# A change to a kernel

A Trainium2 kernel in Tile. Each change is traced through the code before it is run; then its result is given, and at the end why.

## The inputs

From the reference program:

~~~python
D_MODEL = 1024
BATCH = 1
SEQ = 256
DEPTH = 2
EPS = 1e-6
HG_HEADS = 4
HG_HEAD_DIM = 128
HG_DIM = HG_HEADS * HG_HEAD_DIM
GLA_HEADS = 4
GLA_DK = 64
GLA_DV = 128
GLA_KDIM = GLA_HEADS * GLA_DK
GLA_VDIM = GLA_HEADS * GLA_DV
GLA_RANK = 16
GLA_TAU = 16.0
LA_CHUNK = 64
NSA_HEADS = 8
NSA_KV_GROUPS = 2
NSA_REP = NSA_HEADS // NSA_KV_GROUPS
NSA_DH = 64
NSA_DIM = NSA_HEADS * NSA_DH
NSA_KV_DIM = NSA_KV_GROUPS * NSA_DH
CMP_STRIDE = 16
CMP_BLK = 2 * CMP_STRIDE
CMP_HID = 128
SLC_BLK = 64
N_SEL = 16
WIN = 512
Q_BLOCK = 128
ROPE_THETA = 500000.0
ROT_DIM = NSA_DH // 4
N_BRANCH = 3
FF_DIM = ((8 * D_MODEL // 3 + 255) // 256) * 256
IN_SPLITS = (HG_DIM, HG_DIM, HG_DIM, HG_DIM,
             GLA_KDIM, GLA_KDIM, GLA_VDIM, GLA_RANK, GLA_VDIM,
             NSA_DIM, NSA_KV_DIM, NSA_KV_DIM, NSA_KV_DIM, NSA_KV_DIM, NSA_KV_DIM, NSA_KV_DIM,
             3 * NSA_HEADS,
             N_BRANCH * D_MODEL)
IN_COLS = sum(IN_SPLITS)
GRID_W = 64
CTX_LEN = 256
def setup_inputs(seed=0):
    out = dict(first_inputs(seed))
    for name, value in second_inputs(seed + 1).items():
        if name != "x":
            out[name + "_2"] = value
    return out
def setup_inputs(seed=0):
    import zlib
    import numpy as np
    out = dict(_drawn_inputs(seed))
    spreads = {}
    factors = {'hg_lb': 3.184,
     'hg_norm_g': 4.668,
     'gla_norm_g': 4.327,
     'cmp_pos_k': 8.0,
     'ctx_2': 3.136,
     'norm1_g_2': 5.924,
     'norm2_g_2': 4.432,
     'pool_b_2': 7.49,
     'pool_ls_2': 7.775,
     'attn_qg_2': 8.0,
     'attn_kg_2': 8.0,
     'moe_brg_2': 8.0,
     'moe_bre_2': 8.0}
    for name, (base, spread) in spreads.items():
        noise = np.random.default_rng([zlib.crc32(name.encode()), seed]).standard_normal(out[name].shape)
        drawn = base * np.exp(spread * noise) if base else spread * noise
        out[name] = __import__('jax').numpy.asarray(drawn.astype(out[name].dtype))
    for name, factor in factors.items():
        out[name] = (out[name] * factor).astype(out[name].dtype)
    return out
~~~

## The kernel

This version passes the check below. Parts that the changes do not touch are left out, as marked.

~~~python
from itertools import chain
import numpy as np
import concourse.bass as bass
import concourse.tile as tile
from concourse import mybir
from concourse.masks import make_identity
F32 = mybir.dt.float32
F32R = mybir.dt.float32r
BF = mybir.dt.bfloat16
I32 = mybir.dt.int32
AF = mybir.ActivationFunctionType
ALU = mybir.AluOpType
AX = mybir.AxisListType
PSUM = bass.MemoryType.PSUM
T = 256
# ... lines 16 to 18 left out
NEG = -float(2.0 ** 100)
# ... lines 20 to 45 left out
def _vec(v):
    return v.reshape(-1, 128).T
# ... lines 48 to 50 left out
def _pack(inp):
    g = {k: np.asarray(v) for k, v in inp.items()}
    o = {}
    o["xT"] = _kt(g["x"][0].T).reshape(128, -1)
# ... lines 55 to 69 left out
    def c1(w):
        return w.reshape(16, 128, 128).transpose(1, 0, 2).reshape(128, -1)
    o["cw1"] = np.stack([np.stack([c1(g["cmp_w1_k"][l]), c1(g["cmp_w1_v"][l])]) for l in range(2)])
    o["cw2"] = np.stack([np.concatenate([g["cmp_w2_k"][l], g["cmp_w2_v"][l]], 1) for l in range(2)])
# ... lines 74 to 76 left out
    def add(name, a):
        nonlocal off
        VOFF[name] = off
        vs.append(a)
        off += a.shape[1]
    for l in range(2):
# ... lines 83 to 88 left out
        for s in "kv":
            add(f"pos{s}_{l}", g[f"cmp_pos_{s}"][l].reshape(16, 128).T)
    add("fin", _vec(g["final_norm_g"]))
    add("cc", np.stack([g["c_2"].reshape(8, 128).T, g["c_ctx_2"].reshape(8, 128).T], 2).reshape(128, 16))
# ... lines 93 to 98 left out
    add("pb", _vec(g["pool_b_2"][0].reshape(-1)))
# ... lines 100 to 104 left out
    o["ctxT"] = _kt(g["ctx_2"][0].T).reshape(128, -1)
# ... lines 106 to 115 left out
    for l in range(2):
        for e in range(16):
            gu2 = np.concatenate([_kt(g["moe_wg_2"][l, e]), _kt(g["moe_wu_2"][l, e])], 2)
            mo.append(np.stack([gu2[:, :4].reshape(128, -1), gu2[:, 4:].reshape(128, -1),
# ... lines 120 to 122 left out
    return {k: np.ascontiguousarray(v) for k, v in o.items()}
def _consts():
# ... lines 125 to 128 left out
    ang = np.arange(T, dtype=f)[:, None] * inv[None]
    cos, sin = np.cos(ang).astype(f), np.sin(ang).astype(f)
    ct = np.ones((128, T), f)
    st = np.zeros((128, T), f)
    R = np.zeros((128, 128), f)
    for h in range(2):
        b = 64 * h
        ct[b:b + 8] = cos.T
        ct[b + 8:b + 16] = cos.T
        st[b:b + 8] = -sin.T
        st[b + 8:b + 16] = sin.T
        for i in range(8):
            R[b + 8 + i, b + i] = 1
            R[b + i, b + 8 + i] = 1
    c["cos"], c["sin"], c["rot"] = ct, st, R
    c["m16"] = ((p[:, None] <= p[None]) & (p[:, None] // 16 == p[None] // 16)).astype(f)
# ... lines 145 to 160 stand in the diff
    rc = np.stack([pos // 64, pos % 64], 1).astype(f)
    ang = rc[..., None] * inv
    cs, sn = np.cos(ang).astype(f), np.sin(ang).astype(f)
    ct = np.zeros((128, 256), f)
    st = np.zeros((128, 256), f)
    R = np.zeros((128, 128), f)
    for h in range(2):
        for ax in range(2):
            b = 64 * h + 32 * ax
            ct[b:b + 16] = cs[:, ax].T
            ct[b + 16:b + 32] = cs[:, ax].T
            st[b:b + 16] = -sn[:, ax].T
            st[b + 16:b + 32] = sn[:, ax].T
# ... lines 174 to 194 left out
    s2 = np.zeros((128, 8), f)
    for j in range(4):
        for cc in range(2):
            s2[32 * j + cc, 2 * j + cc] = 1
    c["s2"] = s2
    def cat(ks):
        off = {}
        s = 0
        for k in ks:
# ... lines 204 to 210 stand in the diff
    return {"c1": cat(b1), "c2": cat(b2), "mk": cat(mk), "cg": cat(cg), "us": cat(["us"]), "pm": cat(["pm"])}
def turns(*its):
    its = list(its)
    while its:
        i = its.pop(0)
        if next(i, its) is not its:
            its.append(i)
            yield
# ... lines 219 to 229 left out
class Prog:
# ... lines 231 to 249 left out
    def pools(self, ctx):
        return lambda name, bufs, **k: ctx.enter_context(self.tc.tile_pool(name=name, bufs=bufs, **k))
    def pools1(self, ctx):
        P = self.pools(ctx)
        self.st2 = P("st2", 3, side="right")
        self.c1 = P("c1", 1, side="right")
# ... lines 256 to 263 left out
        self.c.update(self.consts("c1", self.c1))
        nc, a = self.nc, self.a
        t = self.t1()[:, :128]
        nc.gpsimd.dma_start(t, a["us"])
        nc.vector.tensor_copy(self.usb, t)
        self.rst = self.c1.tile([128, 512], BF, name="rst")
        nc.vector.memset(self.rst, 1.0)
        nc.vector.memset(self.rst.rearrange("p (n b) -> p n b", b=128)[:, :, 0:1], 0.0)
        self.mb = {}
        for k, (s, w) in a["_off"]["mk"].items():
            t = self.t1()[:, :w]
            nc.gpsimd.dma_start(t, a["mk"][:, s:s + w])
            self.mb[k] = self.c1.tile([128, w], BF, name=k + "b")
            nc.vector.tensor_copy(self.mb[k], t)
        self.lb = self.c1.tile([128, 3, 4], F32, name="lbt")
        d = self.lb[:, 2]
        nc.vector.tensor_sub(d, self.v("lb_1", 0, 4), self.v("lb_0", 0, 4))
# ... lines 281 to 297 stand in the diff
        return {n: t[:, s:s + w] for n, (s, w) in self.a["_off"][k].items()}
    def t4(self, dt=F32):
        return self.a4.tile([128, 4, 256], dt, tag="a4", name="a4")
    def tl(self):
        return self.lg.tile([128, 2, 2, 256], F32R, tag="lg", name="lg")
    def t2(self, dt=F32):
        return self.a2.tile([128, 2, 256], dt, tag="a2", name="a2")
    def t1(self, dt=F32):
        return self.a1.tile([128, 256], dt, tag="a1", name="a1")
# ... lines 307 to 309 left out
    def mx(self):
        return self.pmx.tile([128, 512], F32, tag="mx", name="mx")
    def small(self, shape, tag, dt=F32, bufs=None):
        return self.sm.tile(shape, dt, tag=tag, name=tag, **({"bufs": bufs} if bufs else {}))
    def setup(self):
# ... lines 315 to 318 left out
        self.idf = self.const.tile([128, 128], F32, name="idf")
        make_identity(nc, self.idf)
        self.idb = self.const.tile([128, 128], BF, name="idb")
        nc.vector.tensor_copy(self.idb, self.idf)
        self.one = self.const.tile([128, 8, 2], F32, name="one")
# ... lines 324 to 330 left out
        sg = self.small([128, 8, 2], "sg")
        cc = self.v("cc", 0, 16).rearrange("p (k c) -> p k c", c=2)
        nc.scalar.activation(sg, cc, AF.Tanh, scale=0.5)
# ... lines 334 to 338 left out
        self.usb = self.const.tile([128, 128], BF, name="usb")
# ... lines 340 to 351 left out
    def split(self, t, n=1024):
# ... lines 353 to 359 left out
        nc.scalar.activation(hi[:, :n], t, AF.Copy)
# ... lines 361 to 382 left out
    def prod(self, out, get, i0, xs, first=True, last=True):
        nc = self.nc
        n = len(xs)
        for k, (xh, xl) in enumerate(xs):
# ... lines 387 to 390 left out
    def split_act(self, src, hi, lo, scale=1.0):
        nc = self.nc
        nc.scalar.activation(hi, src, AF.Copy, scale=scale)
        if isinstance(scale, float) and scale == 1.0:
            nc.vector.tensor_sub(lo, src, hi)
        else:
            nc.vector.scalar_tensor_tensor(lo, src, scale, hi, op0=ALU.mult, op1=ALU.subtract)
# ... lines 398 to 412 left out
        ps = self.mx()[:, :2]
        sq = []
        for kt in range(KT):
# ... lines 416 to 422 left out
        for m, (kt, s) in enumerate(sq):
# ... lines 424 to 429 left out
    def spread(self, r):
        pb = self.mx()[:, :256]
# ... lines 432 to 437 left out
        ps = yield from self.rms(x, direct)
        yield
        self.nc.vector.tensor_scalar(v, ps, EPS, None, op0=ALU.add)
# ... lines 441 to 459 left out
        ps = self.mx()
        for kt in range(KT):
# ... lines 462 to 465 left out
    def norm_h(self, x, gname):
# ... lines 467 to 469 left out
        for kt in range(KT):
            self.split_act(x[:, kt], hh[:, kt], hl[:, kt], self.v(gname, kt))
        v = self.small([128, 2, 2], "nr")
# ... lines 473 to 477 left out
        nc.scalar.copy(self.r, self.spread(v[:, 0]))
        return [(hh[:, k], hl[:, k]) for k in range(KT)]
    def bc(self, m, n):
        return m.rearrange("p (o t) -> p o t", o=1).to_broadcast([m.shape[0], n, m.shape[1]])
    def pair(self, get, i, h):
        ps = self.mm()
# ... lines 484 to 488 left out
    def drain(self):
        for _ in self.side:
# ... lines 491 to 494 left out
    def finish(self):
        for _ in self.todo:
# ... lines 497 to 499 left out
    def rows(self, hs, h, W, wide):
        nc = self.nc
        ps = [self.mm().rearrange("p a b -> p (a b)")[:, :W] for i in range(2)]
        for hf, (hi, lo) in enumerate(hs):
            for k in range(wide):
                xh, xl = h[hf * wide + k]
                s = slice(k * W, k * W + W)
                for i in range(2):
                    ts = slice(i * 128, i * 128 + 128)
# ... lines 509 to 514 left out
    def values(self, l, c, h, half):
        hs = (z for q in range(2) for z in self.halves(self.a["w_tm"][l, 2 * c + q], 1024))
        pss = self.rows(hs, h, 512, 2)
        V = self.a4.tile([128, 2, 512], F32, tag="a4", name="V")
        for i, ps in enumerate(pss):
            self.nc.scalar.activation(V[:, i], ps, AF.Copy, scale=self.rt[:, half, i:i + 1])
        return V
    def gates(self, l, c, h):
        nc = self.nc
        hs = (z for q in range(2) for z in self.halves(self.a["w_tm"][l, 2 * c + q], 1024))
        pss = self.rows(hs, h, 512, 2)
        G = self.a4.tile([128, 2, 512], F32, tag="a4", name="G")
        for i, ps in enumerate(pss):
            nc.scalar.activation(G[:, i], ps, AF.Tanh, scale=self.rt[:, 1, i:i + 1])
            nc.vector.scalar_tensor_tensor(G[:, i], G[:, i], 1.0, ps, op0=ALU.add, op1=ALU.mult)
        return G
    def mixer(self, l, x):
# ... lines 532 to 534 left out
        qk = [self.t2() for i in range(4)]
        for i, t in enumerate(qk):
            nc.vector.tensor_mul(t, self.pair(fm, 2 * i, h), self.bc(self.r, 2))
        att = []
        self.side = self.nsa_keys(l, qk[0], qk[1], qk[2:], att)
        XF = self.t4()
        for c in range(2):
            nc.vector.tensor_mul(XF[:, 2 * c:2 * c + 2], self.pair(fm, 12 + 2 * c, h), self.bc(self.r, 2))
        Q = self.t4()
        for c in range(2):
            ps = self.pair(fm, 8 + 2 * c, h)
            q = Q[:, 2 * c:2 * c + 2]
            nc.vector.tensor_mul(q, ps, self.bc(self.r, 2))
            t = self.t2()
            nc.scalar.activation(t, q, AF.Tanh, scale=0.5)
            nc.vector.scalar_tensor_tensor(q, t, 1.0, q, op0=ALU.add, op1=ALU.mult)
        gate = {}
        def gates(mp):
            for b in range(3):
                t = self.mg.tile([128, 2, 256], F32, tag="mg", name="mg")
                nc.vector.tensor_mul(t, self.pair(fm, 20 + 6 * mp + 2 * b, h), self.bc(self.r, 2))
                nc.scalar.activation(t, t, AF.Tanh, scale=0.5)
                gate[mp, b] = t
        P = []
# ... lines 559 to 565 stand in the diff
        for k, (xh, xl) in enumerate(h):
            s = slice(k * 48, k * 48 + 48)
            nc.tensor.matmul(ps, hi[:, s], xh, start=k == 0, stop=False)
            nc.tensor.matmul(ps, hi[:, s], xl, start=False, stop=False)
            nc.tensor.matmul(ps, lo[:, s], xh, start=False, stop=k == KT - 1)
        gz = self.c1.tile([64, 256], F32, tag="gz", name="gz")
        nc.vector.tensor_mul(gz[:48], ps, self.r[:48])
        nc.scalar.activation(gz[:24], gz[:24], AF.Tanh, scale=0.5)
        yn, yh, yg = [], [], []
        self.side = chain(self.side, self.nsa_rows(l, att, gz, yn))
# ... lines 576 to 580 left out
        k = self.t2()
        nc.vector.tensor_mul(k, self.pair(fm, 16, h), self.bc(self.r, 2))
        q = self.t2()
        nc.vector.scalar_tensor_tensor(q, self.pair(fm, 18, h), 0.125, self.bc(self.r, 2), op0=ALU.mult, op1=ALU.mult)
        P = []
        self.side = chain(self.side, self.gla(l, q, k, gz, att[4], P))
# ... lines 587 to 592 left out
        ys = yh + yg + yn
        br = self.stream(a["w_br"][l])
        mix = []
        def branch(mp):
            pss = [self.mx().rearrange("p (j t) -> p j t", j=2) for b in range(3)]
            for j in range(2):
                for b in range(3):
                    self.prod(pss[b][:, j], br, (2 * mp + j) * 12 + 4 * b, ys[4 * b:4 * b + 4])
            acc = gate[mp, 0]
            for b in range(3):
                g = gate[mp, b]
                nc.vector.scalar_tensor_tensor(g, g, 1.0, pss[b], op0=ALU.add, op1=ALU.mult)
# ... lines 605 to 607 left out
            self.split_act(acc, m[:, 0], m[:, 1], 0.5)
            for j in range(2):
                mix.append((m[:, 0, j], m[:, 1, j]))
# ... lines 611 to 620 left out
    def level(self, q, k, b, B, nt, scale=1.0):
# ... lines 622 to 626 left out
        r = b[:, :, H - 1:H].to_broadcast([128, n, H])
        res = []
        for w in range(2):
            e = self.t2()
# ... lines 631 to 635 left out
            nc.scalar.activation(ev, ev, AF.Exp, scale=scale)
            nc.vector.tensor_mul(ev, ev, q[:, :, H:] if w == 0 else k[:, :, :H])
            res.append(ev)
        return res
    def cross(self, q, k, b, nt, scale=1.0):
        nc = self.nc
        e = self.t2()
        qe = e.rearrange("p a b -> p (a b)")[:, :nt * 128].rearrange("p (n b) -> p n b", b=128)
        nc.scalar.activation(qe, b[:, :nt, 128:], AF.Exp, scale=scale)
        nc.vector.tensor_mul(qe, qe, q[:, :nt, 128:])
        e = self.t2()
        ke = e.rearrange("p a b -> p (a b)")[:, :nt * 128].rearrange("p (n b) -> p n b", b=128)
        nc.vector.tensor_sub(ke, b[:, :nt, 127:128].to_broadcast([128, nt, 128]), b[:, :nt, :128])
        nc.scalar.activation(ke, ke, AF.Exp, scale=scale)
        nc.vector.tensor_mul(ke, ke, k[:, :nt, :128])
        return qe, ke
    def diag(self, q, k, b, B, nt, tile, scale=1.0):
# ... lines 653 to 655 left out
        X, E = tile(), tile()
        bv = f(b)
        nc.vector.tensor_sub(f(X), bv, bv[:, :, B // 2 - 1:B // 2].to_broadcast([128, n, B]))
        lim = 40.0 / scale
        nc.vector.tensor_scalar(X, X, lim, -lim, op0=ALU.min, op1=ALU.max)
        nc.scalar.activation(E, X, AF.Exp, scale=scale)
        nc.scalar.activation(X, X, AF.Exp, scale=-scale)
# ... lines 663 to 667 left out
        nc.scalar.activation(E, E, AF.Exp, scale=-1.0)
        nc.scalar.activation(E, E, AF.Ln, bias=1.0)
    def hgrn(self, l, Q, X, res):
        nc = self.nc
        E = self.t4()
        LF = self.t4()
        K = self.t4()
        nc.scalar.activation(E, X, AF.Abs)
        nc.vector.tensor_scalar(LF, X, 0.0, None, op0=ALU.min)
# ... lines 677 to 702 left out
        P0 = self.t4()
        P1 = self.mg.tile([128, 4, 128], F32, tag="mg", name="P1")
# ... lines 705 to 722 left out
            nc.vector.tensor_mul(tmp, pdv, self.bc(self.mb["m16"], 4))
            nc.vector.tensor_add(P1 if c else P0[:, :, :128], tmp, pv)
            yield
        ps = self.mx().rearrange("p (h t) -> p h t", h=4)
        for h in range(4):
            nc.tensor.matmul(ps[:, h], ck[:, h], cq[:, h], start=True, stop=True)
        nc.scalar.copy(P0[:, :, 128:], ps)
        res += [P0, P1]
        yield
    def gla(self, l, q, k, gz, nf, res):
        nc, a = self.nc, self.a
        ps = self.mx().rearrange("p (j t) -> p j t", j=2)
        E = self.t2()
        LF = self.t2()
        for j in range(2):
            nc.tensor.matmul(ps[:, j], nf[32:48, j * 128:j * 128 + 128], gz[32:48], start=True, stop=True)
        for j in range(2):
            bi = self.v(f"glb_{l}", j)
            nc.scalar.activation(E[:, j], ps[:, j], AF.Abs, bias=bi)
# ... lines 742 to 745 left out
        b = self.t2()
# ... lines 747 to 750 left out
        dq, dk = self.diag(q, k, b, 128, 2, self.t2, 1 / 16)
        yield
        P0 = self.t4()
        P1 = self.mg.tile([128, 4, 128], F32, tag="mg", name="P1")
        PP = P0.rearrange("p (j r) t -> p j r t", r=2)
        for r in range(2):
            rs = slice(64 * r, 64 * r + 64)
            ps = self.mx().rearrange("p (c j t) -> p c j t", c=2, j=2)
            px = self.mx()[:, :256].rearrange("p (j t) -> p j t", j=2)
            for j in range(2):
                for c in range(2):
                    s = slice(c * 128, c * 128 + 128)
                    nc.tensor.matmul(ps[:, c, j], dk[rs, j, s], dq[rs, j, s], start=True, stop=True)
                nc.tensor.matmul(px[:, j], ck[rs, j], cq[rs, j], start=True, stop=True)
            mk = self.bc(self.mb["mca"], 2)
            nc.vector.tensor_mul(PP[:, :, r, :128], ps[:, 0], mk)
            nc.vector.tensor_mul(P1.rearrange("p (j r) t -> p j r t", r=2)[:, :, r], ps[:, 1], mk)
            nc.scalar.copy(PP[:, :, r, 128:], px)
            yield
        res += [P0, P1]
    def lin_out(self, l, P, V, G, gname, ys):
        nc = self.nc
        P0, P1 = P
        ss = self.small([128, 2, 4], "ss")
        po = []
        for i in range(2):
            ps = self.mx().rearrange("p (h d) -> p h d", h=4)
            po.append(ps)
            for h in range(4):
                s = slice(h * 128, h * 128 + 128)
                if i == 0:
                    nc.tensor.matmul(ps[:, h], P0[:, h, :128], V[:, 0, s], start=True, stop=True)
                else:
                    nc.tensor.matmul(ps[:, h], P0[:, h, 128:], V[:, 0, s], start=True, stop=False)
                    nc.tensor.matmul(ps[:, h], P1[:, h], V[:, 1, s], start=False, stop=True)
            sq = self.t2().rearrange("p a b -> p (a b)").rearrange("p (h d) -> p h d", h=4)
            nc.scalar.activation(sq, ps, AF.Square)
            nc.vector.tensor_reduce(ss[:, i], sq, axis=AX.X, op=ALU.add)
# ... lines 789 to 792 left out
        nc.vector.tensor_mul(ss, ss, self.rt[:, 1].rearrange("p (i o) -> p i o", o=1).to_broadcast([128, 2, 4]))
        Gv = G.rearrange("p i (h d) -> p i h d", h=4)
        for i in range(2):
            for h in range(4):
                nc.vector.scalar_tensor_tensor(Gv[:, i, h], po[i][:, h], ss[:, i, h:h + 1], Gv[:, i, h], op0=ALU.mult,
                                               op1=ALU.mult)
            yield
        for c in range(2):
            pt = self.mx().rearrange("p (h t) -> p h t", h=2)
            y = self.tl()
            for j in range(2):
                h = 2 * c + j
                for i in range(2):
                    nc.tensor.transpose(pt[:, j, i * 128:i * 128 + 128], Gv[:, i, h], self.idf)
            for j in range(2):
                self.split_act(pt[:, j], y[:, 0, j], y[:, 1, j], self.v(f"{gname}_{l}", 2 * c + j))
                ys.append((y[:, 0, j], y[:, 1, j]))
            yield
    def nsa_keys(self, l, kk, cv, qs, att):
        nc, a = self.nc, self.a
        half = lambda g: slice(64 * g, 64 * g + 64)
        cw1 = [self.load2(a["cw1"][l, i // 2][:, (i % 2) * 1024:(i % 2) * 1024 + 1024]) for i in range(4)]
        def rope(t):
            n = t.shape[1]
            ps = self.mx().rearrange("p (j t) -> p j t", j=2)[:, :n]
            nc.tensor.matmul(ps, self.c["rot"], t, start=True, stop=True)
            s = self.t2()[:, :n]
            nc.vector.tensor_mul(s, ps, self.bc(self.c["sin"], n))
            nc.vector.tensor_mul(t, t, self.bc(self.c["cos"], n))
            nc.vector.tensor_add(t, t, s)
# ... lines 823 to 850 stand in the diff
        ph = self.mx()
        for s in range(2):
            pk = self.mx().rearrange("p (g t) -> p g t", g=4)
            ev = cv[:, s].rearrange("p (t w) -> p w t", w=2)
            for g in range(2):
                for jj in range(2):
                    nc.tensor.matmul(pk[64 * jj:64 * jj + 64, g], self.idf[:, 64 * g:64 * g + 64], ev[:, jj],
                                     start=True, stop=True)
            pos = self.v(f"pos{'kv'[s]}_{l}", 0, 16)
            kb = self.t2().rearrange("p a b -> p (a b)").rearrange("p (j n) -> p j n", j=16)
            nc.gpsimd.memset(kb, 0.0)
            for g in range(2):
                for half8 in range(2):
                    jj = slice(half8 * 8, half8 * 8 + 8)
                    src8 = pk[:, g, half8 * 8:half8 * 8 + 120].rearrange("p (n j) -> p j n", j=8)
                    nc.vector.tensor_tensor(kb[:, jj, 16 * g:16 * g + 15], src8,
                                            pos[:, jj].rearrange("p (j o) -> p j o", o=1).to_broadcast([128, 8, 15]),
# ... lines 868 to 874 left out
        xg, u = self.t1()[:64, :128], self.t1()[:64, :128]
# ... lines 876 to 879 left out
        nc.scalar.activation(u, u, AF.Tanh, scale=C1)
        nc.vector.scalar_tensor_tensor(xg, u, 1.0, xg, op0=ALU.add, op1=ALU.mult)
        yield
        pt = self.mx()
        nc.tensor.transpose(pt[:, :64], xg, self.idf[:64, :64])
        gT = self.t1()[:, :64]
        nc.scalar.activation(gT, pt[:, :64], AF.Copy, scale=0.5)
        pc = self.mx()[:, :32].rearrange("p (g n) -> p g n", g=2)
# ... lines 888 to 948 stand in the diff
            nc.tensor.transpose(pt[:, i * 24:i * 24 + 24], gz[:24, i * 128:i * 128 + 128], self.idf[:24, :24])
# ... lines 950 to 1017 stand in the diff
        gu = self.stream(a["w_gu"][l])
        hid = []
        for m in range(22):
            if m % 2 == 0:
                t = self.tl() if m < 12 else self.a4.tile([128, 2, 2, 256], F32R, tag="a4", name="hid")
            ps = self.pair(gu, 2 * m, h)
            s, z = self.t1(), self.t1()
            nc.vector.tensor_mul(z, ps[:, 0], self.r)
            nc.scalar.activation(s, z, AF.Tanh, scale=0.5)
# ... lines 1027 to 1030 left out
            self.split_act(s, t[:, 0, m % 2], t[:, 1, m % 2], 0.5)
            hid.append((t[:, 0, m % 2], t[:, 1, m % 2]))
        dn = self.stream(a["w_dn"][l])
        stat = self.pad.tile([128, 512], F32, tag="ad", name="ad")[:, :4].rearrange("p (n i) -> p n i", n=2) if l else None
        for mp in range(4):
# ... lines 1036 to 1039 left out
            for j in range(2):
                t = self.t1()
                nc.vector.tensor_mul(t, ps[:, j], self.r)
                nc.vector.tensor_add(x[:, 2 * mp + j], x[:, 2 * mp + j], t)
                if l:
                    t = self.t1()
# ... lines 1046 to 1092 left out
    def adaln(self, l, cs):
        nc, a = self.nc, self.a
        old = None
        for c in list(cs) + [None]:
            ps = None
            if old is not None:
# ... lines 1099 to 1103 left out
                nc.vector.tensor_add(self.MV[:, l, 8 * o:8 * o + 8].rearrange("p (g j) c -> p j g c", j=2),
                                     p2.rearrange("p j (g c) -> p j g c", c=2),
                                     self.v(f"bm_{l}", 8 * o, 8).rearrange("p (g j o) -> p j g o", j=2, o=1)
                                     .to_broadcast([128, 2, 4, 2]))
            if c is not None:
                S = self.as_.tile([128, 256], F32, tag="as", name="as")
# ... lines 1110 to 1148 left out
        for kt in range(KT):
# ... lines 1150 to 1158 left out
    def pool(self, x, seg, r, G, src, ta, fin=None):
# ... lines 1160 to 1163 left out
        nc.vector.tensor_mul(A[:, 1], self.v("pb", 0, 8), A[:, 0])
# ... lines 1165 to 1176 left out
        def residual(g):
            for j in range(2):
# ... lines 1179 to 1181 left out
                nc.scalar.activation(x[:, kt], x[:, kt], AF.Identity, bias=A[:, 1, kt:kt + 1],
                                     scale=fin[0][:, kt:kt + 1] if fin else 1.0)
# ... lines 1184 to 1220 left out
        if fin:
            marks[1] = self.mark
            fin = fin()
            pss = [features(g, *inputs(g)) for g in range(4)]
# ... lines 1225 to 1302 left out
        for g, ps in enumerate(held):
# ... lines 1304 to 1377 left out
        mx = self.small([128, 2, 1], "f_" + tag + "m")
        oh = self.small([128, 2, 16], "f_" + tag + "o")[:, :, :m]
        m2 = self.small([128, 2, 1], "f_" + tag + "n")
        nc.vector.tensor_reduce(mx, w, axis=AX.X, op=ALU.max)
        for t in range(n):
            nc.vector.scalar_tensor_tensor(oh[:, t], w[:, t], mx[:, t], prio, op0=ALU.is_equal, op1=ALU.mult)
        nc.vector.tensor_reduce(m2, oh, axis=AX.X, op=ALU.max)
        nc.vector.tensor_tensor(oh, oh, m2.to_broadcast([128, n, m]), op=ALU.is_equal)
        return mx, oh
    def route(self, l, lg, seg, per):
        nc = self.nc
        S = self.small
        gm, og = self.first(lg[:, :, 0:4], self.c["pr"][:, 0:4], "g")
        em = S([128, 2, 16], "em")
        of = S([128, 2, 4], "of")
# ... lines 1393 to 1413 left out
        pc = S([128, 48], "pc")
# ... lines 1415 to 1423 left out
        gw = S([128, 2, 1], "gw")
        nc.vector.tensor_reduce(gw, eg, axis=AX.X, op=ALU.add)
        nc.vector.reciprocal(gw, gw)
        W = S([128, 2, 2, 1], "W")
# ... lines 1428 to 1444 left out
        r.update(W=W, si=si, cn=cn)
# ... lines 1446 to 1454 left out
    def every_expert(self, l, tok, R):
# ... lines 1456 to 1458 left out
        for seg, (th, tl) in enumerate(tok):
# ... lines 1460 to 1470 left out
        Y = self.b8.tile([128, n, 2, 1024], F32, tag="b8", name="Y")
        nc.gpsimd.memset(Y, 0.0)
        for e in range(16):
            wg = [self.load(a["moe"][l, e, c]).rearrange("p (k n) -> p k n", k=4) for c in range(2)]
            wd = self.load(a["moe"][l, e, 2]).rearrange("p (k n) -> p k n", k=2)
            for t in range(2 * n):
# ... lines 1477 to 1485 left out
                pt = self.mx()[:, :256]
# ... lines 1487 to 1490 left out
                for q in range(2):
                    po = self.mx()
                    qs = slice(q * 512, q * 512 + 512)
# ... lines 1494 to 1511 left out
        self.nc.vector.tensor_tensor(d, io, pm.to_broadcast([128, 2, 4, 64]), op=ALU.is_equal)
        return d
    def experts0(self, R):
# ... lines 1515 to 1517 left out
        with self.tc.If(self.count(R) > 64):
            Y = self.every_expert(0, self.tok, R)
# ... lines 1520 to 1539 left out
    def combine(self, G, r, seg, x):
        nc = self.nc
        W = self.e4([128, 2, 2, 128])
# ... lines 1543 to 1545 left out
        pss = [t().rearrange("p (j t) -> p j t", j=2) for t in (self.mx, self.mx, self.ms, self.ms)]
# ... lines 1547 to 1553 left out
        for kt in range(KT):
            nc.vector.scalar_tensor_tensor(x[:, kt], pss[kt // 2][:, kt % 2], self.mv(0, 5, seg)[:, kt:kt + 1], x[:, kt],
                                           op0=ALU.mult, op1=ALU.add)
    def quad_all(self, l, quad, tok, Dt):
        nc, a = self.nc, self.a
        X = [self.b8.tile([128, 4, 4, 2, 2, 64], F32R, tag="b8", name="xg") for hf in range(2)]
# ... lines 1560 to 1570 left out
        for el in range(4):
# ... lines 1572 to 1586 left out
            pt = self.mx()[:, :256]
# ... lines 1588 to 1591 left out
            po = [self.mx() for q in range(2)]
            for k, (hi, lo) in enumerate(self.halves(a["moe"][l, e, 2], 1024)):
                ks = slice(k * 128, k * 128 + 128)
                for q in range(2):
                    qs = slice(q * 512, q * 512 + 512)
# ... lines 1597 to 1603 left out
    def quad_few(self, l, quad, tok, D, gate, g2r, y):
        nc, a = self.nc, self.a
        X = self.b8.tile([128, 8, 4, 64], F32, tag="b8", name="xg")
# ... lines 1607 to 1614 left out
        for pr in range(2):
            e0 = 4 * quad + 2 * pr
            pt = self.mx()
# ... lines 1618 to 1642 left out
            pt = self.mx()[:, :256]
# ... lines 1644 to 1647 left out
            po = [self.mx() for q in range(2)]
# ... lines 1649 to 1676 left out
    def attn(self, x, xc):
        nc, a = self.nc, self.a
        hs = []
        R = [self.R[0, 0], self.R[0, 1]]
        G = [self.gather(r) for r in R]
        self.vector_row(1, 5, 0)
        for _ in self.shift_rows(1):
            pass
        for seg, xx in enumerate((x, xc)):
            self.combine(G[seg], R[seg], seg, xx)
            th, tl = self.e8(F32R), self.e8(F32R)
# ... lines 1688 to 1698 left out
        half = lambda g: slice(64 * g, 64 * g + 64)
        KA = self.b8.tile([128, 2, 2, 512], F32R, tag="b8", name="KA")
# ... lines 1701 to 1707 left out
        qs = [project(0), project(1)]
# ... lines 1709 to 1722 left out
        for m in range(2):
            p1 = self.mx()[:, :256]
# ... lines 1725 to 1747 left out
        QQ = [self.b8.tile([128, 4, 2, 256], F32R, tag="b8", name="QQ") for _ in range(2)]
        qr = {}
        def queries(c, sq, q):
            QA, QB = QQ[c % 2][:, :2], QQ[c % 2][:, 2]
# ... lines 1752 to 1758 left out
            p1 = self.mx().rearrange("p (j t) -> p j t", j=2)
# ... lines 1760 to 1768 left out
        def heads(c):
            QA, QB = QQ[c % 2][:, :2], QQ[c % 2][:, 2]
            r = qr.pop(c)
            po = self.pmo.tile([128, 2, 256], F32, tag="su", name="po")
            MX, MB, SU = (self.small([128, 2, 2, 2], t) for t in ("amx", "amb", "asu"))
            for m in range(2):
                PT = [self.e4([128, 4, 256]) for g in range(2)]
                for i in range(2):
                    ts = slice(i * 128, i * 128 + 128)
                    pss = [self.ms() for g in range(2)]
# ... lines 1779 to 1785 left out
                    for g in range(2):
                        p = self.t2().rearrange("p a b -> p (a b)")
                        nc.scalar.activation(p, pss[g], AF.Exp, bias=MB[:, i, m, g:g + 1], scale=r[:, i, m, g:g + 1],
                                             accum_out=SU[:, i, m, g:g + 1])
                        pt = self.mx().rearrange("p (k t) -> p k t", k=4)
# ... lines 1791 to 1802 left out
            pb = self.mx().rearrange("p (m t) -> p m t", m=2)
# ... lines 1804 to 1818 left out
        for c, ps in enumerate(early):
# ... lines 1820 to 1868 left out
    def layer1(self, x):
# ... lines 1870 to 1876 left out
        for _ in self.tokens(x, 1, 0, 64, hold, SH, sink):
# ... lines 1878 to 1896 left out
        with self.tc.If(self.count([r]) > 64):
            Y = self.every_expert(1, [tok], [r])[:, 0]
# ... lines 1899 to 1969 left out
~~~

## The check

Each version is built for the chip and then run in the instruction-level simulator with its race detector on. The run must end, and the outputs must be finite and agree with the reference within bounds. A version can fail by a data race, a semaphore race, a deadlock, NaN or inf, wrong values, a read of memory that it has not written, or a refusal by the build. The simulator fills memory that was never written with NaN and refuses most reads of bytes that still belong to an earlier tile. Tile gives a tile its slot at its first write; tiles of one tag take their slots in the order in which the code first writes them, while other ready work may be reordered; a deadlock over slots is found when the kernel is built.

## Change 1, to the kernel above

~~~diff
--- before.py
+++ after.py
@@ -145,16 +145,11 @@
     c["mca"] = (p[:, None] <= p[None]).astype(f)
     tri = np.where(p[None] <= p[:, None], 0, NEG).astype(f)
     c["aqk"] = tri
-    c["akq"] = np.ascontiguousarray(tri.T)
     t = np.arange(T)
     n = np.arange(16)
     ok = ((16 * n + 31)[None] <= t[:, None]) & (n < 15)[None]
     cm = np.where(ok, 0, NEG).astype(f)
     c["cqk"] = np.concatenate([cm[:128], cm[128:]], 1)
-    ckq = np.full((128, T), NEG, f)
-    ckq[0:16] = cm.T
-    ckq[16:32] = cm.T
-    c["ckq"] = ckq
     c["val"] = (t >= 31).astype(f).reshape(2, 128).T
     pos = np.arange(256)
     inv = (10000.0 ** (-np.arange(0, 32, 2, dtype=f) / f(32))).astype(f)
@@ -204,7 +199,7 @@
             off[k] = (s, c[k].shape[1])
             s += c[k].shape[1]
         return np.ascontiguousarray(np.concatenate([c[k] for k in ks], 1).astype(f)), off
-    mk = ["aqk", "akq", "cqk", "ckq", "m16", "mca"]
+    mk = ["aqk", "cqk", "m16", "mca"]
     b1 = ["cos", "sin", "rot", "val"]
     b2 = ["cos2", "sin2", "rot2", "sel"]
     cg = ["iota", "tok", "pr", "s2", "s20"]
@@ -281,17 +276,8 @@
         nc.scalar.activation(self.lb[:, 0], d, AF.Tanh, scale=0.5)
         nc.vector.tensor_scalar(self.lb[:, 1], self.lb[:, 0], -0.5, 0.5, op0=ALU.mult, op1=ALU.add)
         nc.vector.tensor_scalar(self.lb[:, 0], self.lb[:, 0], 0.5, 0.5, op0=ALU.mult, op1=ALU.add)
-        self.KCA, self.KCB = (self.c1.tile([128, 2, 32], F32R, name=n) for n in ("kca", "kcb"))
-        for t in (self.KCA, self.KCB):
-            nc.gpsimd.tensor_copy(t.rearrange("p g n -> p (g n)"), self.usb[:, :1].to_broadcast([128, 64]))
-        for g in range(2):
-            o = slice(64 - 64 * g, 128 - 64 * g)
-            nc.gpsimd.tensor_copy(self.KCB[o, g, 16 * g:16 * g + 16], self.idf[o, 64 - 64 * g:65 - 64 * g].to_broadcast([64, 16]))
-        self.vc = self.c1.tile([32, 2, 65], F32, name="vc")
-        for g in range(2):
-            nc.vector.tensor_copy(self.vc[:, g, 64:65], self.mb["m16"][:32, 16 * g + 15:16 * g + 16])
-        self.VSW = self.c1.tile([128, 2, 4, 65], F32, name="vsw")
-        nc.gpsimd.memset(self.VSW[:, :, :, 64:65], 1.0)
+        self.KC = self.c1.tile([128, 2, 16], F32R, name="kc")
+        self.VSW = self.c1.tile([128, 2, 4, 64], F32, name="vsw")
     def consts(self, k, pool):
         t = pool.tile([128, self.a[k].shape[1]], F32, name="cst_" + k)
         self.nc.gpsimd.dma_start(t, self.a[k])
@@ -559,7 +545,7 @@
         self.side = turns(self.side, self.hgrn(l, Q, XF, P))
         ps = self.rows(self.halves(a["w_nv"][l], 1024), h, 256, 4)
         for i in range(2):
-            nc.scalar.activation(self.VSW[:, i, :, 0:64], ps[i].rearrange("p (b d) -> p b d", d=64), AF.Copy,
+            nc.scalar.activation(self.VSW[:, i], ps[i].rearrange("p (b d) -> p b d", d=64), AF.Copy,
                                  scale=self.rt[:, 0, i:i + 1])
         hi, lo = self.split(self.load(a["w_sm"][l], KT * 48)[:, :KT * 48], KT * 48)
         ps = self.mm()[:48, 0]
@@ -823,28 +809,22 @@
         rope(cv[:, 0:1])
         yield
         rope(kk)
-        KA, KB = self.tl(), self.tl()
+        KA = self.tl()
         KL = self.t2(F32R)
         for g in range(2):
             h, o = half(g), half(1 - g)
             nc.scalar.copy(KA[h, :, g], kk[h])
             nc.vector.tensor_sub(KL[h], kk[h], KA[h, :, g])
             nc.gpsimd.dma_start(KA[o, :, g], KL[h])
-            nc.gpsimd.tensor_copy(KB[h, :, g], KA[h, :, g])
-            for b in range(2):
-                e = 65 - 64 * g + b
-                nc.gpsimd.tensor_copy(KB[o, b, g], self.idf[o, e:e + 1].to_broadcast([64, 256]))
-        yield
-        QA, QB = [self.tl() for c in range(2)], [self.tl() for c in range(2)]
+        yield
+        QA, QL = [self.tl() for c in range(2)], self.tl()
         for c in range(2):
             rope(qs[c])
             for g in range(2):
                 h, o = half(g), half(1 - g)
                 nc.scalar.copy(QA[c][h, :, g], qs[c][h])
-                nc.vector.tensor_sub(QB[c][h, :, g], qs[c][h], QA[c][h, :, g])
+                nc.vector.tensor_sub(QL[h, c], qs[c][h], QA[c][h, :, g])
                 nc.gpsimd.dma_start(QA[c][o, :, g], QA[c][h, :, g])
-                zero = self.idf[o, 64 * g:64 * g + 1].rearrange("p (a b) -> p a b", a=1).to_broadcast([64, 2, 256])
-                nc.gpsimd.tensor_copy(QB[c][o, :, g], zero)
             yield
         cw2 = self.small([128, 128], "cw2", bufs=1)
         nc.gpsimd.dma_start(cw2, a["cw2"][l])
@@ -888,61 +868,26 @@
         for g in range(2):
             for o in range(2):
                 nc.tensor.matmul(pc[half(o), g], cw2[:, :64], gT[:, 16 * g:16 * g + 16], start=True, stop=True)
-        KC = [self.KCA[:, g, 16 * g:16 * g + 16] for g in range(2)]
         for g in range(2):
-            h, o = half(g), half(1 - g)
-            nc.scalar.copy(KC[g], pc[:, g])
-            nc.vector.tensor_sub(KC[g][o], pc[o, g], KC[g][o])
-            nc.scalar.copy(self.KCB[h, g, 16 * g:16 * g + 16], KC[g][h])
-        pvc = self.mx()[:32, :64]
-        nc.tensor.matmul(pvc, gT[:, 32:], cw2[:, 64:128], start=True, stop=True)
-        for g in range(2):
-            nc.vector.tensor_mul(self.vc[:, g, :64], pvc, self.mb["m16"][:32, 16 * g + 15:16 * g + 16].to_broadcast([32, 64]))
-        yield
-        MX = self.small([128, 2, 8, 3], "mxt")
-        for i in range(2):
-            qq = slice(i * 128, i * 128 + 128)
-            n = (i + 1) * 128
-            for c in range(2):
-                for jj in range(2):
-                    pss = [self.mx().rearrange("p (b t) -> p b t", b=2) for g in range(2)]
-                    for b in range(2):
-                        for g in range(2):
-                            h = half(g)
-                            nc.tensor.matmul(pss[g][:, b, :n], QA[c][h, jj, g, qq], KA[h, b, g, :n], start=True, stop=False)
-                        for g in range(2):
-                            nc.tensor.matmul(pss[g][:, b, n - 128:n], self.idb, self.mb["aqk"], start=False, stop=True)
-                    for g in range(2):
-                        nc.vector.tensor_reduce(MX[:, i, c * 4 + g * 2 + jj, 1:3], pss[g][:, :, :n], axis=AX.X, op=ALU.max)
-                yield
-        pqs = [self.mx()[:, :128].rearrange("p (i c j n) -> p i c j n", i=2, c=2, j=2) for g in range(2)]
-        MXv = MX.rearrange("p i (c g j) b -> p i c g j b", c=2, g=2)
-        for i in range(2):
-            m = self.bc(self.mb["cqk"][:, i * 16:i * 16 + 16], 4)
-            for g in range(2):
-                nc.tensor.matmul(pqs[g][:, i].rearrange("p c j n -> p (c j) n"), self.idb, m, start=True, stop=False)
-            for k in range(4):
-                for g in range(2):
-                    nc.tensor.matmul(pqs[g][:, i, k // 2, k % 2], QA[k // 2][half(g), k % 2, g, i * 128:i * 128 + 128],
-                                     KC[g][half(g)], start=False, stop=k == 3)
-            for g in range(2):
-                nc.vector.tensor_reduce(MXv[:, i, :, g, :, 0:1], pqs[g][:, i], axis=AX.X, op=ALU.max)
-        pt = self.mx()
-        for i in range(2):
-            nc.tensor.transpose(pt[:24, i * 128:i * 128 + 128], MX[:, i].rearrange("p h b -> p (h b)"), self.idf)
-        yield
-        NM = self.t1(F32R)
-        nc.scalar.activation(NM[:24], pt[:24, :256], AF.Copy, scale=-1.0)
-        for k in range(8):
-            c, g, jj = k // 4, k // 2 % 2, k % 2
-            nc.gpsimd.dma_start(QB[c][64 - 64 * g:67 - 64 * g, jj, g], NM[3 * k:3 * k + 3])
+            o = half(1 - g)
+            nc.scalar.copy(self.KC[:, g], pc[:, g])
+            nc.vector.tensor_sub(self.KC[o, g], pc[o, g], self.KC[o, g])
+        gx = self.t1()[:, :128]
+        nc.gpsimd.tensor_copy(gx.rearrange("p (g j n) -> p g j n", g=2, j=4),
+                              gT[:, 32:].rearrange("p (g o n) -> p g o n", g=2, o=1).to_broadcast([128, 2, 4, 16]))
+        pvc = self.mx()[:, :64]
+        nc.tensor.matmul(pvc, gx, cw2[:, 64:128], start=True, stop=True)
+        own = self.mb["m16"].rearrange("p (h n) -> p h n", n=16)[:, :, 15:16].to_broadcast([128, 8, 64])
+        vc = self.t2().rearrange("p j (h d) -> p (j h) d", d=64)
+        nc.vector.tensor_mul(vc, pvc.rearrange("p (o d) -> p o d", o=1).to_broadcast([128, 8, 64]), own)
         gw = self.small([48, 256], "glw", bufs=1)
         nc.gpsimd.dma_start(gw[32:48], a["gw2"][l])
-        att += [KA, KB, QA, QB, gw]
+        att += [KA, QA, QL, vc, gw]
         yield
     def nsa_rows(self, l, att, gz, ys):
         nc, a = self.nc, self.a
-        KA, KB, QA, QB, _ = att
+        KA, QA, QL, vc, _ = att
+        half = lambda g: slice(64 * g, 64 * g + 64)
         gt = self.small([128, 2, 8, 3], "gt")
         pt = self.mx()[:, :48]
         for i in range(2):
@@ -950,68 +895,82 @@
         nc.vector.tensor_scalar(gt.rearrange("p i h b -> p (i h b)"), pt, 0.5, 0.5, op0=ALU.mult, op1=ALU.add)
         nc.vector.tensor_mul(gt[:, :, :, 0], gt[:, :, :, 0],
                              self.c["val"].rearrange("p (i o) -> p i o", o=1).to_broadcast([128, 2, 8]))
-        PC = [self.t2(), self.t2()]
-        for c in range(2):
-            ps = self.mx().rearrange("p (j t) -> p j t", j=2)
-            nc.tensor.matmul(ps[:32], self.idb[:32, :32], self.bc(self.mb["ckq"][:32], 2), start=True, stop=False)
-            for g in range(2):
-                nc.tensor.matmul(ps[:32], self.KCA[:, g], QA[c][:, :, g], start=False, stop=False)
-            for g in range(2):
-                nc.tensor.matmul(ps[:32], self.KCB[:, g], QB[c][:, :, g], start=False, stop=g == 1)
-            nc.scalar.activation(PC[c][:32], ps[:32], AF.Exp, scale=0.125)
-        yield
-        Y = self.t4().rearrange("p a b -> p (a b)").rearrange("p (i g j d) -> p i g j d", i=2, g=2, j=4)
-        ops = ((KA, QA), (KB, QB))
-        for c in range(2):
-            P0, P1 = [], []
-            for g in range(2):
-                p0 = self.t4().rearrange("p a b -> p (a b)").rearrange("p (b j t) -> p b j t", b=2, j=2)
-                p1 = self.t2().rearrange("p a b -> p (a b)").rearrange("p (b j t) -> p b j t", b=2, j=2)
-                ps1 = self.mx().rearrange("p (b j t) -> p b j t", b=2, j=2)
+        gv = gt.rearrange("p i (c j g) b -> p g c j i b", c=2, j=2)
+        W = self.small([128, 2, 8, 1], "mxt")
+        pc = self.t1()
+        pcv = pc.rearrange("p (i h n) -> p i h n", i=2, h=8)
+        for g in range(2):
+            pq = self.mx()[:, :128].rearrange("p (i h n) -> p i h n", i=2, h=4)
+            for i in range(2):
+                qq = slice(i * 128, i * 128 + 128)
+                nc.tensor.matmul(pq[:, i], self.idb, self.bc(self.mb["cqk"][:, i * 16:i * 16 + 16], 4), start=True, stop=False)
+                for h in range(4):
+                    nc.tensor.matmul(pq[:, i, h], QA[h // 2][:, h % 2, g, qq], self.KC[:, g], start=False, stop=False)
+                    nc.tensor.matmul(pq[:, i, h], QL[half(g), h // 2, h % 2, qq], self.KC[half(g), g], start=False, stop=h == 3)
+            hs = slice(4 * g, 4 * g + 4)
+            nc.vector.tensor_reduce(W[:, :, hs], pq, axis=AX.X, op=ALU.max)
+            nc.vector.tensor_tensor(pcv[:, :, hs], pq, W[:, :, hs].to_broadcast([128, 2, 4, 16]), op=ALU.subtract)
+        nc.scalar.activation(pc, pc, AF.Exp, scale=0.125)
+        yield
+        nc.vector.tensor_reduce(W, pcv, axis=AX.X, op=ALU.add)
+        nc.vector.reciprocal(W, W)
+        nc.vector.tensor_mul(W.rearrange("p i (g j) o -> p i g (j o)", g=2), W.rearrange("p i (g j) o -> p i g (j o)", g=2),
+                             gt.rearrange("p i (j g) b -> p i g j b", g=2)[:, :, :, :, 0])
+        nc.vector.tensor_mul(pcv, pcv, W.to_broadcast([128, 2, 8, 16]))
+        pt = self.mx()[:, :256]
+        for i in range(2):
+            nc.tensor.transpose(pt[:, i * 128:i * 128 + 128], pc[:, i * 128:i * 128 + 128], self.idf)
+        PC = self.t1()
+        nc.scalar.copy(PC, pt)
+        yield
+        for g in range(2):
+            y = self.tl()
+            for c in range(2):
+                PA = self.t4().rearrange("p (j b) t -> p j b t", j=2)
+                PB = self.t2().rearrange("p j (b t) -> p j b t", b=2)
+                pb = self.mx().rearrange("p (j b t) -> p j b t", j=2, b=2)
+                for jj in range(2):
+                    M, U = (self.small([128, 2, 2, 1], z) for z in ("nsm", "nsu"))
+                    ps, es = [], []
+                    for i in range(2):
+                        qq, n = slice(i * 128, i * 128 + 128), (i + 1) * 128
+                        p = self.mx().rearrange("p (b t) -> p b t", b=2)[:, :, :n]
+                        nc.tensor.matmul(p, QA[c][:, jj, g, qq], KA[:, :, g, :n], start=True, stop=False)
+                        nc.tensor.matmul(p, QL[half(g), c, jj, qq], KA[half(g), :, g, :n], start=False, stop=False)
+                        nc.tensor.matmul(p[:, :, n - 128:], self.idb, self.bc(self.mb["aqk"], 2), start=False, stop=True)
+                        nc.vector.tensor_reduce(M[:, i], p, axis=AX.X, op=ALU.max)
+                        nc.vector.tensor_scalar(M[:, i], M[:, i], -0.125, None, op0=ALU.mult)
+                        ps.append(p)
+                    for i, p in enumerate(ps):
+                        e = self.t2()[:, :, :(i + 1) * 128]
+                        for b in range(2):
+                            nc.scalar.activation(e[:, b], p[:, b], AF.Exp, bias=M[:, i, b], scale=0.125, accum_out=U[:, i, b])
+                        es.append(e)
+                    yield
+                    nc.vector.reciprocal(U, U)
+                    nc.vector.tensor_mul(U[:, :, :, 0], U[:, :, :, 0], gv[:, g, c, jj, :, 1:3])
+                    pa = self.mx().rearrange("p (b t) -> p b t", b=2)
+                    for i, e in enumerate(es):
+                        nc.vector.tensor_mul(e, e, U[:, i].to_broadcast([128, 2, (i + 1) * 128]))
+                        for b in range(2):
+                            nc.tensor.transpose(pa[:, b, i * 128:i * 128 + 128], e[:, b, :128], self.idf)
+                            if i:
+                                nc.tensor.transpose(pb[:, jj, b], e[:, b, 128:], self.idf)
+                    nc.scalar.copy(PA[:, jj], pa)
+                    yield
+                nc.vector.tensor_copy(PB, pb)
+                t = 2 * g + c
+                po = self.mx()[:, :256]
+                nc.tensor.matmul(po, vc[:, 2 * t:2 * t + 2].rearrange("p h d -> p (h d)"), PC, start=True, stop=False)
                 for b in range(2):
-                    ps0 = self.mx().rearrange("p (j t) -> p j t", j=2)
-                    for kt, o in ((0, ps0), (1, ps1[:, b])):
-                        ks, q0 = slice(kt * 128, kt * 128 + 128), kt * 128
-                        for w, (K, Q) in enumerate(ops):
-                            nc.tensor.matmul(o, K[:, b, g, ks], Q[c][:, :, g, q0:], start=w == 0, stop=False)
-                        nc.tensor.matmul(o[:, :, :128], self.idb, self.bc(self.mb["akq"], 2), start=False, stop=True)
-                    nc.scalar.activation(p0[:, b], ps0, AF.Exp, scale=0.125)
-                nc.scalar.activation(p1, ps1, AF.Exp, scale=0.125)
-                P0.append(p0)
-                P1.append(p1)
+                    for kt in range(2):
+                        for jj in range(2):
+                            nc.tensor.matmul(po[half(jj), kt * 128:], self.VSW[:, kt, 2 * b + g], PB[:, jj, b] if kt else PA[:, jj, b],
+                                             start=False, stop=b + kt == 2)
+                self.split_act(po, y[:, 0, c], y[:, 1, c])
                 yield
-            for jj in range(2):
-                j = 2 * c + jj
-                for i in range(2):
-                    po = self.mx()[:, :390].rearrange("p (g b d) -> p g b d", g=2, b=3)
-                    qq = slice(i * 128, i * 128 + 128)
-                    nc.tensor.matmul(po[:, :, 0], PC[c][:32, jj, qq], self.vc, start=True, stop=True)
-                    for g in range(2):
-                        for b in range(2):
-                            nc.tensor.matmul(po[:, g, 1 + b], P0[g][:, b, jj, qq], self.VSW[:, 0, b * 2 + g],
-                                             start=True, stop=i == 0)
-                            if i:
-                                nc.tensor.matmul(po[:, g, 1 + b], P1[g][:, b, jj], self.VSW[:, 1, b * 2 + g], start=False,
-                                                 stop=True)
-                    w = self.small([128, 2, 3, 1], "w")
-                    nc.vector.reciprocal(w, po[:, :, :, 64:65])
-                    nc.vector.tensor_mul(w[:, :, :, 0], w[:, :, :, 0], gt[:, i, 2 * j:2 * j + 2])
-                    ob = self.t2().rearrange("p a b -> p (a b)")[:, :384].rearrange("p (g b d) -> p g b d", g=2, b=3)
-                    nc.vector.tensor_mul(ob, po[:, :, :, 0:64], w.to_broadcast([128, 2, 3, 64]))
-                    nc.vector.tensor_reduce(Y[:, i, :, j], ob.rearrange("p g b d -> p g d b"), axis=AX.X, op=ALU.add)
-                    yield
-        Yv = Y.rearrange("p i g j d -> p i (g j d)")
-        for c in range(2):
-            ps = self.mx().rearrange("p (k t) -> p k t", k=2)
-            for k in range(2):
-                for i in range(2):
-                    s = (2 * c + k) * 128
-                    nc.tensor.transpose(ps[:, k, i * 128:i * 128 + 128], Yv[:, i, s:s + 128], self.idf)
-            y = self.tl()
-            self.split_act(ps, y[:, 0], y[:, 1])
-            for k in range(2):
-                ys.append((y[:, 0, k], y[:, 1, k]))
-            yield
+            for c in range(2):
+                ys.append((y[:, 0, c], y[:, 1, c]))
     def ffn(self, l, x):
         nc, a = self.nc, self.a
         h = self.norm_h(x, f"n2_{l}")
~~~

### Trace

1. The diff, hunk by hunk.
- `_consts`: `akq` and `ckq` go; `mk` becomes `aqk, cqk, m16, mca`.
- `pools1`: `KCA`, `KCB`, `vc` and their fills go; new `KC` [128,2,16] F32R; `VSW` becomes [128,2,4,64] with no ones column.
- `mixer`: the copy writes `VSW[:, i]` whole.
- `nsa_keys`, keys and queries: `KB`, `QB` go; `QL` is one `lg` tile; `lg` holds `KA`, two `QA`, `QL`.
- `nsa_keys`, tail: `KC` written from `pc`; new `gx` (`a1`), `pvc` [128,64] (`mx`), `vc` (`a2`); the maxima block goes; `att` keeps five entries.
- `nsa_rows`: scores in query-major form; tags `mxt`, `nsm`, `nsu`, `a1`, `a2`, `a4`, `lg`, `mx`; outputs `po` [128,256] into `y`.

2. Removed names. No printed line still uses `akq`, `ckq`, `KCA`, `KCB` or `self.vc`. `att[4]` is still `gw`, which `gla` takes. The removed blocks held no explicit waits.

3. Writers before readers. `KA[h, :, g]` is copied, `KA[o, :, g]` comes by DMA from `KL[h]`; both g fill all 128 partitions. `QL[h, c]` is written for both halves and both c. `KC[:, g]` is copied from `pc[:, g]`, then half o becomes the residual. `gx` reads `gT[:, 32:]`, written by the Copy over 64 columns, SBUF to SBUF on GpSimd. `W[:, :, hs]` and `pcv[:, :, hs]` cover heads 0-3 and 4-7. `M[:, i]` and `U[:, i, b]` are written for every i, b before the reciprocal. `pb[:, jj, b]` is written at i=1 for both jj and b. No unwritten read shows.

4. Split product. Half h: QA hi times KA hi. Half o: QA hi (the DMA copy) times KL. Second matmul: `QL[half(g)]` times `KA[half(g)]`, both starting at partition 64g. All three terms are present, likewise with `KC`.

5. Compressed scores, written-bits. `pq` is 128 columns of one bank. i=0: the mask matmul with `start=True` writes columns 0-63 and eight matmuls add there. i=1: `start=True` clears the bank's bits and writes columns 64-127. The Trainium skill, "PSUM — Partial Sum Buffer", says this clears bits and not data, and that matmuls complete in program order. Group 0 is finished by then, and the reduce reads both halves intact.

6. Row tiles in that group. For g=1 the `QL` matmul uses rows 64-127 with K=64, between K=128 matmuls into the same bank and columns. Is that two row tiles writing one bank together? The same page warns of different row tiles of one tiling mode. Within one `pq` or one `p` only `half(g)` occurs as a 64-row tile, and the K=128 neighbours occupy those rows too. g=0 and g=1 use different tiles. The measured collision case is not met; the mixed case stays a small doubt.

7. Masked rows. For t<31 every `cqk` entry is -2^100, the scores vanish in fp32, and `pq - W` is 0. Exp gives 1, the sum 16, the reciprocal is finite, and `val` in `gt[:, :, :, 0]` zeroes it. For t≥31 column 15 gives exp(-huge)=0. In the selected and window branches the diagonal of `aqk` is 0, so each row has a finite maximum and U≥1.

8. Head indices. The old code put gate head at `2*j+g` with j=2c+jj. New `gv` splits h as `(c j g)` = 4c+2jj+g: equal. `W` order is 4g+h with h=2c+jj; the gate view `(j g)` to `g j` picks head 2j+g: equal. `gv[:, g, c, jj, :, 1:3]` is [128,i,b] like `U[:, :, :, 0]`.

9. Compressed values. `gx` column 64g+16j+n holds `gT[:, 32+16g+n]`, so `pvc` row p=16H+n, H=4g+j, is group g's value n. `own[p, h]` = `m16[p, 16h+15]` = 1 exactly when p//16=h. `PC` row 16H+n, column 128i+q. For t=2g+c, `vc[:, 2t:2t+2]` are heads 4g+2c+jj; t=0 gives 0,1, t=3 gives 6,7. Output partition 64jj+d matches `po[half(jj)]`.

10. `po` accumulation. The first matmul, `start=True`, writes 128 partitions by 256 columns and sets all bits. Then kt=0: `VSW[:, 0, 2b+g]` with `PA[:, jj, b]` (keys 0-127, queries 0-255) into all columns; kt=1: `PB[:, jj, b]` (keys 128-255, queries 128-255) into `128:`. All add. `stop=b + kt == 2` falls on b=1, kt=1 for jj=0 and jj=1, the last write of each half. Columns 0-127 see no stop of their own; the skill page says the last flag has no effect on hardware. The old `ys` block s=2c+k covered g=s//2, heads 2(s%2)+{0,1}; the new order (g, c) is the same.

11. `p` for i=0 is [128,2,128] with step 256 inside one bank; all three matmuls address columns the first has set. For i=1 it is 512 columns, the bank limit, and the mask lands on `128:` of each b. In `pa` and `pb` the transposes are fp32, disjoint, nothing accumulates.

12. `mx` slots, c=0. Write order: `p0`, `p1`, `pa`(jj=0, i=0), `pb` (i=1), then jj=1: `p0`, `p1`, `pa`. `p0`, `p1` free after their Exp, which needs an `a2` slot and, for `U`, an `nsu` slot. `pb` lives until `tensor_copy(PB, pb)`. For jj=1: `p0` and `p1` can run one after another if needed, then `pa`. So `pb` plus one or two slots suffice. The passing `branch` has its three `pss` open together in written order, since `for j` is outer, so at least three likely exist. The depth of `pmx` is left out, as is whether main-stream `mx` tiles are held across the yields.

13. `a2` and `lg` slots. `lg` demand falls: `KA`, 2 `QA`, `QL`, plus two `y` is six, equal to the old six of `KA`, `KB`, `QA`, `QB`. The old `y` tiles came after those died; new `y` (g=0) is written while four are live, five, and `y` (g=1) is first written at c=0 while all four are still read, six. With `yh` (two tiles, held until `branch`) order matters: `yh` and `yg` writes are placed in left-out lines. In `a2`, `vc` is now held from `nsa_keys` to the last `po`, with two `e` or, after them, `PB`; the old code held two `PC` and two `p1`, four, against three now. `vc` starts earlier, beside `hgrn`'s temporaries, while `kk` and `qs` are dead by then. Pool depths are left out; the printed counts show no growth.

14. Legality. Every VectorE op has at most one PSUM tensor input. `tensor_sub(QL[h, c], qs[c][h], QA[c][h, :, g])` has both SBUF inputs at the same start partition. The F32R matmuls into `pq` and `p` write all 128 partitions; the ones into `po[half(jj)]` are plain F32, as the passing `pc[half(o), g]` form is. GpSimd touches no PSUM.

15. Weighing. No printed line leads to a certain failure; values, indices and written-bits trace through. The open risks are slots in `lg`, `a2` and `mx` with unseen depths, then the 64-row matmul of step 6. The riskiest new access is the accumulation into `po[half(jj), kt * 128:]`, closed by `nc.tensor.matmul(po, vc[...], PC, start=True, stop=False)`, which covers the whole region first. The version is expected to pass.

Verdict before the run: it passes the check (chance of passing: 62 in 100).

### Result

The version passed the check. It also gave the right result on a Trainium2 chip.

## Why change 1 passed

A near version failed with a data race:

~~~text
PsumBankConflict: PSUM bank conflict (core 0): PE WRITE(mx_1406) and the earlier PE WRITE(mx_1406) both use PSUM bank 6, partitions 0-31, and nothing orders them: the earlier instruction is PE instruction #792 and engine PE is only synchronized with PE instructions through #728. PSUM collision: two Tensor Engine matmuls from different row tiles (stationary operands at SBUF partitions 0 and 64, tiling mode 64x128) write the same PSUM bank quadrant (partitions 0-127 and 0-127) without ordering. The PE array runs different row tiles of one tiling mode concurrently; on trn2 this is NRT error 1004 (PSUM_COLLISION) at 4 or more fp32 columns per matmul and silently wrong sums at 1-2 columns.
[cut]
~~~

From that version to this one (the hunks that bear on the fault; one other is left out):

~~~diff
--- before.py
+++ after.py
@@ -898,16 +898,17 @@
         gv = gt.rearrange("p i (c j g) b -> p g c j i b", c=2, j=2)
         W = self.small([128, 2, 8, 1], "mxt")
-        pq = self.mx()[:, :256].rearrange("p (i h n) -> p i h n", i=2, h=8)
-        for i in range(2):
-            qq = slice(i * 128, i * 128 + 128)
-            nc.tensor.matmul(pq[:, i], self.idb, self.bc(self.mb["cqk"][:, i * 16:i * 16 + 16], 8), start=True, stop=False)
-            for h in range(8):
-                g, c, jj = h // 4, h // 2 % 2, h % 2
-                nc.tensor.matmul(pq[:, i, h], QA[c][:, jj, g, qq], self.KC[:, g], start=False, stop=False)
-                nc.tensor.matmul(pq[:, i, h], QL[half(g), c, jj, qq], self.KC[half(g), g], start=False, stop=h == 7)
-        nc.vector.tensor_reduce(W, pq, axis=AX.X, op=ALU.max)
         pc = self.t1()
         pcv = pc.rearrange("p (i h n) -> p i h n", i=2, h=8)
-        nc.vector.tensor_tensor(pcv, pq, W.to_broadcast([128, 2, 8, 16]), op=ALU.subtract)
+        for g in range(2):
+            pq = self.mx()[:, :128].rearrange("p (i h n) -> p i h n", i=2, h=4)
+            for i in range(2):
+                qq = slice(i * 128, i * 128 + 128)
+                nc.tensor.matmul(pq[:, i], self.idb, self.bc(self.mb["cqk"][:, i * 16:i * 16 + 16], 4), start=True, stop=False)
+                for h in range(4):
+                    nc.tensor.matmul(pq[:, i, h], QA[h // 2][:, h % 2, g, qq], self.KC[:, g], start=False, stop=False)
+                    nc.tensor.matmul(pq[:, i, h], QL[half(g), h // 2, h % 2, qq], self.KC[half(g), g], start=False, stop=h == 3)
+            hs = slice(4 * g, 4 * g + 4)
+            nc.vector.tensor_reduce(W[:, :, hs], pq, axis=AX.X, op=ALU.max)
+            nc.vector.tensor_tensor(pcv[:, :, hs], pq, W[:, :, hs].to_broadcast([128, 2, 4, 16]), op=ALU.subtract)
         nc.scalar.activation(pc, pc, AF.Exp, scale=0.125)
         yield
~~~

The exposed place is the compressed-score group, where `QL[half(g), ...]` is a 64-row stationary operand at partition 0 for g=0 and at partition 64 for g=1. The Trainium skill, "PSUM — Partial Sum Buffer", states the rule: different row tiles of one tiling mode must not write one bank and quadrant without synchronisation. It records error 1004 from 4 fp32 columns per matmul upward. The message agrees, and these matmuls write 16 columns.

The near version kept all eight heads in one tile, `pq = self.mx()[:, :256]`, with `g = h // 4`. Heads 0-3 wrote the bank from rows 0-63 and heads 4-7 from rows 64-127. That fits "stationary operands at SBUF partitions 0 and 64, tiling mode 64x128", with both writes on `mx_1406`. The message names no source line, but the near version's `pq` is the only printed `mx` tile written from 64-row stationary slices at both 0 and 64, so the pair is two `QL` matmuls of different g. The 128-row `QA` matmul issued between them did not count as ordering.

This version puts `pq = self.mx()[:, :128]` inside `for g in range(2)`, so each row tile has its own PSUM tile. Two live tiles take different banks, and a reused slot waits for the VectorE reads of the earlier tile. The kernel before the change was protected the same way, by `pqs`, one `mx` tile per g. The near version on a chip: not run.

The trace in hindsight. Step 6 decided it: "g=0 and g=1 use different tiles". Its remark on the K=128 neighbours gives no ordering that the race detector accepts between slices at 0 and 64, since the near version had such neighbours and failed. Step 15 ranked `po` above this place.

Step 13 miscounts at least twice. "while all four are still read, six": `QA[0]` is last read by the c=0 scores of g=1, before `split_act` first writes that `y`, so the NSA peak in `lg` is five against the old six, and "`lg` demand falls" holds. "two `PC` and two `p1`, four": `ob` was live beside them, so five.

Steps 12 and 13 rested on left-out pool depths; the build found no slot deadlock, which settles them. The doubt over 64-row beside 128-row matmuls in one bank raised no conflict in the simulator, and the chip run gave the right result.

To carry over. When a change adds matmuls whose stationary operand is a 64-row slice such as `half(g)`, list the start partitions of those slices for each PSUM tile they write. Slices at 0 and 64 in one tiling mode that write one bank and quadrant need separate tiles or an ordering, and a full-height matmul issued between them was not accepted as one.
